# A change to a kernel

A Trainium2 kernel in raw Bass. Each change is traced through the code before it is run; then its result is given, and at the end why.

## The inputs

From the reference program:

~~~python
D_MODEL = 2048
BATCH = 1
SEQ = 256
DEPTH = 2
N_EVEN = (DEPTH + 1) // 2
N_ODD = DEPTH // 2
N_MEM = 256
RMS_EPS = 1e-6
D_FF = 4 * D_MODEL
DN_HEADS = 8
DN_HEAD_DIM = 128
DN_WIDTH = DN_HEADS * DN_HEAD_DIM
DN_CONV = 3
DN_CHUNK = 64
SC_WIDTH = D_MODEL - DN_WIDTH
SC_CONV = 3
EV_IN = 4 * DN_WIDTH + 4 * DN_HEADS + 3 * SC_WIDTH
EV_OUT = DN_WIDTH + SC_WIDTH
DSA_PATTERNS = ((128, 1), (512, 4), (2048, 16))
DSA_GROUPS = len(DSA_PATTERNS)
DSA_HEADS_PER_GROUP = 4
DSA_HEAD_DIM = 128
DSA_HEADS = DSA_GROUPS * DSA_HEADS_PER_GROUP
DSA_QKV = DSA_HEADS * DSA_HEAD_DIM
DSA_OUT = DSA_HEADS_PER_GROUP * DSA_HEAD_DIM
REL_BUCKETS = 32
REL_MAX_DIST = 1024
NEG_INF = -1e30
RW_HEADS = 8
RW_HEAD_DIM = 64
RW_WIDTH = RW_HEADS * RW_HEAD_DIM
RW_DECAY_LORA = 64
RW_AAA_LORA = 64
RW_GATE_LORA = 128
RW_SPLITS = (RW_WIDTH, RW_WIDTH, RW_WIDTH, RW_DECAY_LORA, RW_DECAY_LORA, RW_AAA_LORA, RW_AAA_LORA, RW_GATE_LORA)
RW_IN = sum(RW_SPLITS)
RW_GN_EPS = 64e-5
XA_HEADS = 4
~~~

The reference program's inputs, by name, type and shape:

~~~text
x: float32 [1, 256, 2048]
mem: float32 [1, 256, 2048]
rel_bias: float32 [32, 12]
norm_mix: float32 [2, 2048]
norm_xattn: float32 [2, 2048]
norm_mem: float32 [2, 2048]
norm_ffn: float32 [2, 2048]
xa_wq: float32 [2, 2048, 512]
xa_wk: float32 [2, 2048, 512]
xa_wv: float32 [2, 2048, 512]
xa_wo: float32 [2, 512, 2048]
xa_qn: float32 [2, 128]
xa_kn: float32 [2, 128]
ffn_w1: float32 [2, 2048, 8192]
ffn_w2: float32 [2, 8192, 2048]
ev_w_in: float32 [1, 2048, 7200]
ev_w_out: float32 [1, 2048, 2048]
dn_conv: float32 [1, 3072, 3]
dn_a_log: float32 [1, 2, 8]
dn_dt_bias: float32 [1, 2, 8]
dn_norm: float32 [1, 128]
sc_conv: float32 [1, 1024, 3]
od_w_in: float32 [1, 2048, 6528]
od_w_out: float32 [1, 1024, 2048]
ca_qn: float32 [1, 128]
ca_kn: float32 [1, 128]
rw_mu: float32 [1, 1920]
rw_w0: float32 [1, 2, 512]
rw_w2: float32 [1, 2, 64, 512]
rw_a0: float32 [1, 2, 512]
rw_a2: float32 [1, 2, 64, 512]
rw_g2: float32 [1, 128, 512]
rw_k_k: float32 [1, 512]
rw_k_a: float32 [1, 512]
rw_r_k: float32 [1, 8, 64]
rw_ln_w: float32 [1, 512]
rw_ln_b: float32 [1, 512]
~~~

## The kernel

This version passes the check below. Parts that the changes do not touch are left out, as marked.

~~~python
from contextlib import ExitStack
import concourse.bass as bass
from concourse import mybir
P = 128
D = 2048
S = 256
NT = S // P
KD = D // P
RAW = 4
SPLIT = 4
AHEAD = SPLIT
UNIT = 1024
# ... lines 13 to 21 left out
MULT, ADD, SUB, MAX = ALU.mult, ALU.add, ALU.subtract, ALU.max
# ... lines 23 to 34 left out
RW_W = RW_H * RW_N
RW_F = RW_W // P
# ... lines 37 to 40 left out
LEVELS = 7
# ... lines 42 to 52 left out
    at, chunk, unit = {}, 0, 0
    for name, chunks, units in GEMMS:
        at[name] = (chunk, unit)
# ... lines 56 to 71 left out
    at, n = {}, 0
    for name, width in table:
        at[name] = slice(n, n + width)
# ... lines 75 to 78 left out
        self.engine, self.sem, self.n = engine, sem, 0
# ... lines 80 to 83 left out
def build(nc, x_in, mem_in, stream, small, wide, masks, bias_table, rel_bias, bias_line, bias_rows, x_out):
# ... lines 85 to 89 left out
    with ctx:
        def sem(name):
            return ctx.enter_context(nc.semaphore(name))
        at = [1152]
# ... lines 94 to 124 left out
        aux = bank[4:]
# ... lines 126 to 135 left out
        def W(at, *shape):
            return view(work, at, *shape)
        def H(at, *shape):
            return view(hwork, at, *shape)
        def R(at, *shape):
            return view(rwork, at, *shape)
        def four(ap):
            return ap[:, :].rearrange("p (m n) -> p m n", n=P)
        def const_of(name, i, width=P):
            return const[:, C[name].start + i * width:C[name].start + (i + 1) * width]
        ident = const[:, C["ident"]]
# ... lines 147 to 166 left out
        s_xo, s_xoh, s_xoT = sem("s_xo"), sem("s_xoh"), sem("s_xoT")
        s_uh, s_u = sem("s_uh"), sem("s_u")
        s_ysp, s_abw = sem("s_ysp"), sem("s_abw")
        s_gqk = sem("s_gqk")
# ... lines 171 to 176 stand in the diff
        s_dss, s_cum, s_cumv, s_dms, s_dsd, s_dE, s_stats = (
            sem(n) for n in ("s_dss", "s_cum", "s_cumv", "s_dms", "s_dsd", "s_dE", "s_stats"))
        s_pre, s_diff, s_D, s_eg, s_AT, s_qtg, s_vb = (
            sem(n) for n in ("s_pre", "s_diff", "s_D", "s_eg", "s_AT", "s_qtg", "s_vb"))
# ... lines 181 to 192 left out
        s_wide, s_rw, s_rtanh, s_rwm, s_rlw0, s_lw, s_rgm, s_rgs, s_ram, s_ra, s_rvt, s_rv = (
            sem(n) for n in ("s_wide", "s_rw", "s_rtanh", "s_rwm", "s_rlw0", "s_lw", "s_rgm", "s_rgs", "s_ram", "s_ra", "s_rvt", "s_rv"))
# ... lines 195 to 202 left out
        NORM_NO = {name: i for i, name in enumerate(NORMS)}
# ... lines 204 to 224 left out
        def pe_keep_busy(out, n):
            for _ in range(n):
                nc.tensor.matmul(out[:, 0:256], lhsT=ident, rhs=const[:, 0:256], start=True, stop=True)
        def write_hi(act, u, turn=0):
# ... lines 229 to 233 left out
            nc.scalar.activation(split_hi[:, u % SPLIT], raw[:, b % RAW, (u % 2) * UNIT:(u % 2 + 1) * UNIT],
                                 ACT.Copy).then_inc(s_hi, 1)
        def write_lo(dve, u, turn=0):
            b = u // 2
            dve.wait_ge(s_hi, turn * FF_UNITS + (u + 1))
            nc.vector.tensor_tensor(split_lo[:, u % SPLIT], raw[:, b % RAW, (u % 2) * UNIT:(u % 2 + 1) * UNIT],
                                    f32(split_hi[:, u % SPLIT]), SUB).then_inc(s_lo, 1)
# ... lines 241 to 309 left out
        def _(sp):
# ... lines 311 to 318 left out
            sp.dma_start(bias_rows.rearrange("h p n -> p h n"),
                         bias_line.unsqueeze(0).broadcast_to([P, DSA_H, 512])).then_inc(s_bias_out, 16)
# ... lines 321 to 329 left out
        def pe_norm(pe, name, before=()):
            n, e = NORM_NO[name], SCALED.index(name) + 1
            pe.wait_ge(s_xn, e)
            for sem_, value in before:
# ... lines 334 to 434 left out
        def take_row_chunk(act, name, c, dst):
# ... lines 436 to 438 left out
            for t in range(NT):
                nc.scalar.activation(dst(t), banks[t][:, :], ACT.Copy).then_inc(taken, 1)
        def act_memory_root(act, l):
            act.wait_ge(s_mk_ms, l + 1)
            _, mk_ms, mk_sd, _ = mk_st[l]
            nc.scalar.activation(mk_sd, mk_ms, ACT.Sqrt).then_inc(s_mk_sd, 1)
        def act_memory_keys(act, l):
            for b in range(2):
                act.wait_ge(s_mk_tr, 2 * l + b + 1)
                nc.scalar.activation(mem_kT[l][:, 2 * b:2 * b + 2, :], aux[2 + b][:, :].rearrange("p (h s) -> p h s", s=S),
                                     ACT.Copy).then_inc(s_mkT, 1)
        def dve_memory_squares(dve, l):
            mk_ss, mk_ms, _, _ = mk_st[l]
# ... lines 452 to 458 left out
        def dve_memory_keys(dve, l):
            _, _, mk_sd, mk_r = mk_st[l]
# ... lines 461 to 545 left out
        def pt_out(b):
            t, hp = b // 2, b % 2
            dst = xpT[:, :, 2 * hp:2 * hp + 2, t * P:(t + 1) * P].rearrange("p m i s -> p i m s")
            return dst, aux[b][:, :].rearrange("p (i m s) -> p i m s", i=2, s=P)
        def act_out_cross(act, l, out_name):
# ... lines 551 to 611 left out
            for t in range(NT):
                nc.scalar.activation(mem_v[l][:, t, :], banks[t][:, :], ACT.Copy, scale=mm_rs[:, t:t + 1]).then_inc(taken, 1)
            for n, b in enumerate(XB):
# ... lines 615 to 617 left out
                dst, src = pt_out(b)
# ... lines 619 to 621 left out
            for b in range(2):
                act.wait_ge(s_xo, 2 * l + b + 1)
                nc.scalar.activation(oT_hi[:, 2 * b:2 * b + 2, :], aux[b][:, :].rearrange("p (h s) -> p h s", s=S),
                                     ACT.Copy).then_inc(s_xoh, 1)
# ... lines 626 to 634 left out
        def dve_out_cross(dve, l, out_name):
# ... lines 636 to 688 left out
            for n, b in enumerate(XB):
# ... lines 690 to 692 left out
                dst, src = pt_out(b)
                nc.vector.tensor_copy(dst, src).then_inc(s_xpt_d, 1)
            for b in range(2):
                dve.wait_ge(s_xoh, 2 * l + b + 1)
                nc.vector.tensor_tensor(oT_lo[:, 2 * b:2 * b + 2, :], aux[b][:, :].rearrange("p (h s) -> p h s", s=S),
                                        f32(oT_hi[:, 2 * b:2 * b + 2, :]), SUB).then_inc(s_xoT, 1)
# ... lines 699 to 734 left out
        def act_ffn(act, l):
            name = f"ffn{l}"
            hi_upto(act, starts[name][1] + AHEAD)
            def one_turn(turn, last):
                for c in range(FF_CHUNKS):
                    split_in_turn(write_hi, act, l, c, turn, last)
                    if c >= 4:
                        continue
# ... lines 743 to 758 left out
        def dve_ffn(dve, l):
            name = f"ffn{l}"
            lo_upto(dve, starts[name][1] + AHEAD)
            def one_turn(turn, last):
                for c in range(FF_CHUNKS):
                    split_in_turn(write_lo, dve, l, c, turn, last)
                    if c < 4:
                        dve.wait_ge(s_uh, turn * 4 + (4 * FF_TURNS * l + c + 1))
                        nc.vector.tensor_tensor(u_lo[:, 4 * c:4 * c + 4, :].rearrange("p k s -> p (k s)"), usq[:, c],
                                                f32(u_hi[:, 4 * c:4 * c + 4, :].rearrange("p k s -> p (k s)")), SUB).then_inc(s_u, 1)
                        continue
                    banks, taken = chunk_banks(name, c)
                    dve.wait_ge(s_used, turn * FF_UNITS + chunk_done(name, c))
                    for t in range(NT):
                        cols = x[:, t, (c - 4) * 512:(c - 3) * 512]
                        nc.vector.scalar_tensor_tensor(out=cols, in0=banks[t][:, :], scalar=linv[:, t:t + 1], in1=cols,
# ... lines 775 to 781 stand in the diff
                return ap.rearrange("p m (n two s) -> p m n two s", two=2, s=size)[:, :, :, int(right)]
            return ap.rearrange("p (n two s) -> p n two s", two=2, s=size)[:, :, int(right)]
        def level_mask(d, level):
            i = C["level"].start + (d * LEVELS + level) * P
            return const[:, i:i + P].unsqueeze(1).broadcast_to([P, 4, P])
        def nth(group, level, d, first=0, count=LEVELS):
            return (group * count + level - first) * 2 + d + 1
        def iv_p_of(group, level, d):
# ... lines 790 to 867 stand in the diff
        yscT = W(10240, 8, S)
        G = 12288
        stage = [W(G + 1032 * i, 4, S + 2) for i in range(2)]
        conv = [W(G + 2064 + 1024 * i, 4, S) for i in range(2)]
        cgate = W(G + 4112, 4, S)
        abT = W(17408, S)[0:32]
        dn_vT = W(6144, DN_H, S)
        q_sq, k_sq = H(0, DN_H, S), H(2048, NT, DN_H, P)
        dn_AT = [R(2048, 2, 4, P), W(G, 2, 4, P)]
        dn_Tt = [R(1024, 2, 4, P), W(G + 2048, 2, 4, P)]
        QKT = [R(0, 2, 4, P), H(0, 2, 4, P)]
# ... lines 879 to 886 stand in the diff
        def stat(at, n=32):
            return st[:, 128 + at:128 + at + n].rearrange("p (t n) -> p t n", t=NT)
        abv, beta, xb, ax, soft, decay_g = stat(0, 64), stat(64), stat(96), stat(128), stat(160), stat(192)
# ... lines 890 to 902 left out
        def pe_even(pe):
# ... lines 904 to 906 left out
            for k in range(KD):
                cols = slice(32 * k, 32 * k + 32)
# ... lines 909 to 915 left out
            for t in range(NT):
                m = nc.tensor.transpose(aux[1][:, 32 * t:32 * t + 32], abT[:, t * P:(t + 1) * P], ident[0:32, 0:32])
# ... lines 918 to 927 left out
            for b in range(8):
                for t in range(NT):
                    for i in range(2):
                        src = (dn_kT, dn_vT)[b // 4][:, 2 * (b % 4) + i, t * P:(t + 1) * P]
                        m = nc.tensor.transpose(bank[b][:, (2 * t + i) * P:(2 * t + i + 1) * P], src, ident)
# ... lines 933 to 935 left out
            for t in range(NT):
                for kind, masks_ in enumerate(((1, 3), (2, 0))):
# ... lines 938 to 954 left out
            for hp in range(DN_GROUPS):
                def between(slot):
                    if hp and slot < 5:
# ... lines 958 to 964 stand in the diff
                if u not in (2, 3):
                    return
                pe.wait_ge(s_y, u - 1)
                for b in range(2 * u - 4, 2 * u - 2):
                    for i in range(2):
                        for t in range(NT):
                            m = nc.tensor.transpose(aux[b][:, (2 * i + t) * P:(2 * i + t + 1) * P],
                                                    y_tok[:, t, 2 * b + i, :], ident)
# ... lines 973 to 980 left out
        def pe_delta_pre(pe, hp, d):
# ... lines 982 to 987 left out
            for i in range(2):
                for t in range(NT):
                    h, cols = 2 * hp + i, slice((2 * i + t) * P, (2 * i + t + 1) * P)
                    tile = slice(t * P, (t + 1) * P)
                    g_col = decay_g[:, t, 8 * d + h:8 * d + h + 1].broadcast_to([P, P])
                    b_col = brk[:, t, 8 * d + h:8 * d + h + 1].broadcast_to([P, P])
                    products = [(b[0], g_col, const_of("causal", 2 * d + 1)), (b[1], b_col, ident)]
# ... lines 995 to 1000 left out
        def pe_delta_tail(pe, hp, step):
            Tt = dn_Tt[hp % 2]
            at = lambda d, i: slice((2 * d + i) * P, (2 * d + i + 1) * P)
            both = [(d, i) for d in range(2) for i in range(2)]
            if step == 0:
                nxt = min(hp + 1, DN_GROUPS - 1)
                pe.wait_ge(s_AT, 2 * nxt + 2)
# ... lines 1008 to 1013 stand in the diff
                m.then_inc(s_vn1, 1)
            elif step == 1:
                pe.wait_ge(s_vn1s, hp + 1)
# ... lines 1017 to 1026 left out
            elif step == 3:
                pe.wait_ge(s_R, hp + 1)
                for d, i in both:
                    m = nc.tensor.matmul(bank[3][:, at(d, i)], lhsT=Tt[:, d, 2 * i + 1 - FIRST[d]], rhs=vb2[:, d, i],
# ... lines 1031 to 1044 left out
        def act_even(act):
            nc.scalar.activation(ab_hi[:, :], par[:, Q["ab_w"]], ACT.Copy).then_inc(s_abw, 1)
# ... lines 1047 to 1053 left out
            def silu(c):
                act.wait_ge(s_cv, c + 1)
                dst = (dn_qT, dn_kT, dn_vT)[c // 2][:, 4 * (c % 2):4 * (c % 2) + 4, :]
                nc.scalar.activation(dst, conv[c % 2], ACT.Silu).then_inc(s_silu, 1)
            for c in range(6):
# ... lines 1059 to 1065 left out
                for b in range(2):
                    nc.scalar.activation(stage[c % 2][:, 2 * b:2 * b + 2, 1:S + 1],
                                         banks[b][:, :].rearrange("p (h s) -> p h s", s=S), ACT.Copy).then_inc(taken, 1)
# ... lines 1069 to 1077 left out
            for half in range(2):
# ... lines 1079 to 1084 left out
                for b in range(2):
                    nc.scalar.activation(cgate[:, 2 * b:2 * b + 2, :], banks[b][:, :].rearrange("p (h s) -> p h s", s=S),
                                         ACT.Copy).then_inc(taken, 1)
# ... lines 1088 to 1091 left out
            for b in range(4):
                act.wait_ge(s_kvt, b + 1)
                dst = dn_k.rearrange("p t (h e) -> p t h e", e=P)[:, :, 2 * b:2 * b + 2, :]
                nc.scalar.activation(dst, bank[b][:, :].rearrange("p (t h e) -> p t h e", t=NT, e=P),
                                     ACT.Copy).then_inc(s_kv_a, 1)
# ... lines 1097 to 1102 left out
            for hp in range(DN_GROUPS):
                def between(level):
# ... lines 1105 to 1114 left out
            for b in range(4):
                nc.scalar.activation(hT_hi[:, 8 + 2 * b:10 + 2 * b, :], yscT[:, 2 * b:2 * b + 2, :], ACT.Copy).then_inc(s_ysp, 1)
# ... lines 1117 to 1120 left out
            for b in range(4):
                act.wait_ge(s_yt, b + 1)
                nc.scalar.activation(hT_hi[:, 2 * b:2 * b + 2, :], aux[b][:, :].rearrange("p (h s) -> p h s", s=S),
                                     ACT.Copy).then_inc(s_ysp, 1)
# ... lines 1125 to 1132 left out
        def act_delta_tail(act, hp, steps):
            for step in steps:
                ready, src, dst, done = ((s_vn1, 0, vn1, s_vn1s), (s_S, 1, S1, s_Ss), (s_vn2, 3, vn2, s_vn2s))[step]
                act.wait_ge(ready, hp + 1)
                nc.scalar.activation(dst.rearrange("p d i e -> p (d i) e"), four(bank[src]), ACT.Copy).then_inc(done, 1)
# ... lines 1138 to 1152 left out
        def dve_even(dve):
# ... lines 1154 to 1158 left out
            nc.vector.tensor_tensor(ab_lo[:, :], par[:, Q["ab_w"]], f32(ab_hi[:, :]), SUB).then_inc(s_abw, 1)
# ... lines 1160 to 1171 left out
            for c in range(6):
                _, taken = chunk_banks("ev_qkv", c)
# ... lines 1174 to 1212 left out
            for b in range(4):
                dst = dn_v.rearrange("p t (h e) -> p t h e", e=P)[:, :, 2 * b:2 * b + 2, :]
                nc.vector.tensor_copy(dst, bank[4 + b][:, :].rearrange("p (t h e) -> p t h e", t=NT, e=P)).then_inc(s_kv_d, 1)
# ... lines 1216 to 1237 left out
            for hp in range(DN_GROUPS):
                def between(level):
# ... lines 1240 to 1251 left out
            for b in range(4):
                dve.wait_ge(s_ysp, b + 1)
                nc.vector.tensor_tensor(hT_lo[:, 8 + 2 * b:10 + 2 * b, :], yscT[:, 2 * b:2 * b + 2, :],
                                        f32(hT_hi[:, 8 + 2 * b:10 + 2 * b, :]), SUB).then_inc(s_yT, 1)
# ... lines 1256 to 1268 left out
            for b in range(4):
                dve.wait_ge(s_ysp, b + 5)
                nc.vector.tensor_tensor(hT_lo[:, 2 * b:2 * b + 2, :], aux[b][:, :].rearrange("p (h s) -> p h s", s=S),
                                        f32(hT_hi[:, 2 * b:2 * b + 2, :]), SUB).then_inc(s_yT, 1)
# ... lines 1273 to 1275 left out
        def dve_delta_diff(dve, hp, d):
            b = pre_banks(hp, d)
            dve.wait_ge(s_pre, 2 * hp + d + 1)
            for m, t, j, _ in each_of(hp, d):
                i_ = nc.vector.scalar_tensor_tensor(out=Dm[:, d, m], in0=b[0][:, m * P:(m + 1) * P],
                                                    scalar=cum[:, t, j:j + 1], in1=const_of("neg", d), op0=SUB, op1=ADD)
            i_.then_inc(s_diff, 1)
        def dve_delta_masks(dve, hp, d):
            b = pre_banks(hp, d)
            dve.wait_ge(s_D, 2 * hp + d + 1)
            dve_step(nc.vector.tensor_tensor(DB[:, d], Dm[:, d], four(b[1]), MULT))
            for m, t, _, kh in each_of(hp, d):
                nc.vector.scalar_tensor_tensor(out=QKT[hp % 2][:, d, m], in0=bank[3][:, m * P:(m + 1) * P],
                                               scalar=dn_rn[:, t, kh:kh + 1], in1=Dm[:, d, m], op0=MULT, op1=MULT)
            for m, t, _, kh in each_of(hp, d):
                i_ = nc.vector.scalar_tensor_tensor(out=dn_AT[hp % 2][:, d, m], in0=bank[2][:, m * P:(m + 1) * P],
# ... lines 1292 to 1303 left out
        def dve_delta_out(dve, hp):
# ... lines 1305 to 1311 left out
            own = slice(2 * hp, 2 * hp + 2)
            dve_step(nc.vector.tensor_tensor(o_sq, o_tok[:, :, own, :], o_tok[:, :, own, :], MULT))
            dve_step(nc.vector.reduce_sum(o_ss.rearrange("p (t h) -> p t h", t=NT)[:, :, own], o_sq, AX_X))
        def pool_delta_values(pool, hp):
            if hp:
                pool.wait_ge(s_o, hp)
            for d in range(2):
                t1, t2 = FIRST[d], 1 - FIRST[d]
                for dst, src, t, w in ((vb1, dn_v, t1, beta), (vb2, dn_v, t2, beta), (kd1, dn_k, t1, kds)):
                    v = src[:, t, 2 * hp * P:(2 * hp + 2) * P].rearrange("p (i e) -> p i e", e=P)
                    m = nc.gpsimd.tensor_tensor(dst[:, d], v, lanes(per_dir(w, t, d, hp), P), MULT)
            m.then_inc(s_vb, 1)
        def pool_delta_pre(pool, hp, d):
            t2 = 1 - FIRST[d]
            pool.wait_ge(s_AT, 2 * hp + d + 1)
            AT = dn_AT[hp % 2]
            for level in range(2):
                pool_inv_mask(pool, hp, [AT[:, 0], AT[:, 1]], dn_inv[hp % 2], level, d)
            pool.wait_ge(s_eg, 2 * hp + d + 1)
            nc.gpsimd.tensor_tensor(qTg[hp % 2][:, d], dn_qT[:, 2 * hp:2 * hp + 2, t2 * P:(t2 + 1) * P], eg[:, d],
# ... lines 1332 to 1342 stand in the diff
                        pool_delta_values(pool, hp)
                if hp + 1 < DN_GROUPS:
                    for d in range(2):
                        pool_delta_pre(pool, hp + 1, d)
# ... lines 1347 to 1360 left out
        def act_bias(act):
            act.dma_start(rel[0:N_BUCKETS], rel_bias).then_inc(s_bt_in, 16)
            act.dma_start(btab, bias_table.rearrange("b (g n) -> b g n", g=DSA_G)).then_inc(s_bt_in, 16)
            for g in range(DSA_G):
                act.wait_ge(s_bias_m, g + 1)
                nc.scalar.activation(brow[:, g, :], aux[g][0:DSA_HG, :], ACT.Copy).then_inc(s_bias_s, 1)
# ... lines 1367 to 1374 left out
        bias, oPT = H(0, NT, DSA_H, S), H(6144, 2, 6, P)
# ... lines 1376 to 1464 left out
        def act_window(act):
            act.wait_ge(s_gqk, 2)
            for c in range(3):
# ... lines 1468 to 1472 left out
                for b in range(2):
                    v = banks[b][:, :].rearrange("p (h s) -> p h s", s=S)
                    nc.scalar.activation(oq_sq[:, c % 2, 2 * b:2 * b + 2, :], v, ACT.Square)
                    nc.scalar.activation(oq[:, 4 * c + 2 * b:4 * c + 2 * b + 2, :], v, ACT.Copy, scale=gca).then_inc(taken, 1)
# ... lines 1477 to 1485 left out
            for c in range(4):
# ... lines 1487 to 1491 left out
                for b in range(2):
                    n = 1 if (c, b) == (3, 1) else 2
                    nc.scalar.activation(rstage[c % 2][:, 2 * b:2 * b + n, 1:S + 1],
                                         banks[b][:, 0:n * S].rearrange("p (h s) -> p h s", s=S), ACT.Copy).then_inc(taken, 1)
# ... lines 1496 to 1502 left out
            for b in range(0, 6, 2):
                act.wait_ge(s_okt, b + 1)
                nc.scalar.activation(okT[:, 2 * b:2 * b + 2, :], aux[b % 4][:, :].rearrange("p (h s) -> p h s", s=S),
                                     ACT.Copy).then_inc(s_okT_a, 1)
# ... lines 1507 to 1514 left out
            for n, (hg, t) in enumerate(ITEMS):
# ... lines 1516 to 1521 left out
                nc.scalar.activation(oPT[:, p, 4:6, :], aux[2 * p + 1][:, 0:256].rearrange("p (m s) -> p m s", s=P),
                                     ACT.Copy).then_inc(s_optT, 1)
# ... lines 1524 to 1526 left out
                nc.scalar.activation(ycT[:, hg, t * P:(t + 1) * P], bank[p][:, 0:P], ACT.Copy).then_inc(s_oyc, 1)
        def dve_window(dve):
# ... lines 1529 to 1587 left out
            for n, (hg, t) in enumerate(ITEMS):
# ... lines 1589 to 1595 left out
                if n >= len(ITEMS) - RW_F:
                    f = n - (len(ITEMS) - RW_F)
# ... lines 1598 to 1605 left out
        rT, krT, vrT, wagT = W(9216, RW_F, S), W(10240, RW_F, S), W(11264, RW_F, S), W(12288, 3, S)
        rstage = [W(13056 + 1032 * i, 4, S + 2) for i in range(2)]
        ln_wb = W(17664, 2, RW_W)
        kk0T, ksqT, kmsT, krsT = (R(1024 * i, RW_F, S) for i in range(4))
        kkT, rv, lw, gout = W(0, RW_F, S), W(1024, NT, RW_W), W(2048, NT, 2, RW_W), W(4096, NT, RW_W)
        kdT, aT = W(5120, 2, RW_F, S), W(7168, 2, RW_F, S)
        wide_w = W(13056, 2560)
        w2, a2, g2, w0 = (wide_w[:, WD[n]] for n in ("w2", "a2", "g2", "w0"))
        rpr = W(16640, RW_F, S)
        MAT = [V(0, 2, 4, 4, P) for V in (R, H)]
        RA = [V(4096, 2, NT, 2, P) for V in (R, H)]
# ... lines 1617 to 1624 stand in the diff
        y_add = mem_kT[1].rearrange("p h s -> p (h s)").rearrange("p (t n) -> p t n", t=NT)
        mid_w, side_w = st[:, 336:351], st[:, 352:367]
        one_ka = st[:, 368:372]
        bon = st[:, 376:392].rearrange("p (t h) -> p t h", t=NT)
# ... lines 1629 to 1632 left out
        def pe_rwkv(pe):
# ... lines 1634 to 1645 left out
            for b in range(2):
                for t in range(NT):
                    for i in range(2):
                        m = nc.tensor.transpose(bank[6 + b][:, (2 * t + i) * P:(2 * t + i + 1) * P],
                                                vrT[:, 2 * b + i, t * P:(t + 1) * P], ident)
                m.then_inc(s_rvt, 1)
# ... lines 1652 to 1664 left out
            for t in range(NT):
                for f in range(RW_F):
# ... lines 1667 to 1677 left out
            for f in range(RW_F):
                def between(slot):
                    if f and slot < 6:
                        pe_rwkv_tail(pe, f - 1, slot)
                    if f + 1 < RW_F and slot == CUM_SLOT:
# ... lines 1683 to 1689 stand in the diff
                pe.wait_ge(s_y, b + 3)
                for i in range(2):
                    for t in range(NT):
                        m = nc.tensor.transpose(aux[b][:, (2 * i + t) * P:(2 * i + t + 1) * P],
                                                Ytok[:, t, (2 * b + i) * P:(2 * b + i + 1) * P], ident)
# ... lines 1695 to 1712 left out
        def pe_rwkv_pairs(pe, f, d):
# ... lines 1714 to 1720 left out
            for t in range(NT):
                for j, lhs in enumerate((btl[f % 2], ktl[f % 2])):
                    for i in range(2):
                        bk = pair_banks(f, d)[2 * i + t]
                        rows = slice(64 * i, 64 * i + 64)
                        m = nc.tensor.matmul(bk[:, j * 256:(j + 1) * 256], lhsT=lhs[rows, d, t, :],
                                             rhs=RA[f % 2][rows, d, t].rearrange("p k s -> p (k s)"), start=True, stop=True)
                        if j:
                            m.then_inc(s_rM, 1)
        def pe_rwkv_tail(pe, f, step):
            Tt, mat, ra = rw_Tt[f % 2], MAT[f % 2], RA[f % 2]
            both = [(d, i) for d in range(2) for i in range(2)]
            at = lambda d, i: slice((2 * d + i) * RW_N, (2 * d + i + 1) * RW_N)
            if step == 0:
                pe.wait_ge(s_rMAT, 8 * min(f + 2, RW_F))
                for d in range(2):
                    for j, src in enumerate((btl[f % 2], ktl[f % 2])):
                        m = nc.tensor.transpose(bank[2][:, (2 * d + j) * P:(2 * d + j + 1) * P], src[:, d, FIRST_T[d], :], ident)
                m.then_inc(s_rbt, 1)
                for d, i in both:
                    t1, h = FIRST_T[d], 2 * f + i
                    m = nc.tensor.matmul(bank[3][:, at(d, i)], lhsT=mat[:, d, 2 * i + t1, 2],
                                         rhs=rv[:, t1, h * RW_N:(h + 1) * RW_N], start=True, stop=True)
# ... lines 1744 to 1749 stand in the diff
                                         start=True, stop=True)
                m.then_inc(s_vn1, 1)
            elif step == 2:
# ... lines 1753 to 1769 left out
            elif step == 4:
                pe.wait_ge(s_R, f + 5)
                for d, i in both:
                    m = nc.tensor.matmul(bank[2][:, at(d, i)], lhsT=Tt[:, d, 2 * i + 1 - FIRST_T[d]], rhs=Z2[:, d, i],
# ... lines 1774 to 1791 left out
        def act_rwkv(act):
            act.dma_start(wide_w, wide[:, 0:2560]).then_inc(s_wide, 16)
            for t in range(NT):
                act.wait_ge(s_rgm, t + 1)
                nc.scalar.activation(gout[:, t, :], bank[4 + t][:, :], ACT.Copy).then_inc(s_rgs, 1)
# ... lines 1797 to 1807 left out
            for f in range(RW_F):
                def between(level):
# ... lines 1810 to 1813 left out
                    if f + 1 == RW_F and level == 4:
                        act.wait_ge(s_o, 4 + RW_F - 1)
                        hi_upto(act, starts["od_out"][1] + AHEAD)
                    if f + 1 == RW_F and level == 5:
                        act.wait_ge(s_oms, RW_F)
# ... lines 1819 to 1822 left out
            act.wait_ge(s_o, 4 + RW_F)
            for b in range(2):
                nc.scalar.activation(hT_hi[:, 2 * b:2 * b + 2, :], ycT[:, 2 * b:2 * b + 2, :], ACT.Copy).then_inc(s_ysp, 1)
            for b in range(2):
                if b:
                    act.wait_ge(s_oms, RW_F + 1)
                    nc.scalar.activation(norm_of(gsd, 3, 1), norm_of(gms, 3, 1), ACT.Sqrt).then_inc(s_osd, 1)
                act.wait_ge(s_yt, b + 5)
                nc.scalar.activation(hT_hi[:, 4 + 2 * b:6 + 2 * b, :], aux[b][:, :].rearrange("p (h s) -> p h s", s=S),
                                     ACT.Copy).then_inc(s_ysp, 1)
# ... lines 1833 to 1839 left out
        def act_rwkv_tail(act, f, level):
            c4 = lambda v: v.rearrange("p d i e -> p (d i e)")
            if level == 1:
                act.wait_ge(s_rbt, f + 1)
                nc.scalar.activation(BK.rearrange("p d k c -> p (d k) c"), four(bank[2]), ACT.Copy).then_inc(s_rBK, 1)
                act.wait_ge(s_rz1, f + 1)
                nc.scalar.activation(c4(Z1), bank[3][:, 0:256], ACT.Copy).then_inc(s_rz1s, 1)
            ready, src, dst, scale, done = ((s_vn1, 3, U1, -1.0, s_vn1s), (s_kS, 3, Z2, 1.0, s_R),
                                            (s_vn2, 2, U2, -1.0, s_vn2s))[level - 1]
            act.wait_ge(ready, f + 5)
            nc.scalar.activation(c4(dst), bank[src][:, 0:256], ACT.Copy, scale=scale).then_inc(done, 1)
# ... lines 1851 to 1862 left out
        def dve_rwkv(dve):
# ... lines 1864 to 1870 left out
            for b in range(2):
                dve.wait_ge(s_rvt, b + 1)
# ... lines 1873 to 1895 left out
            for f in range(RW_F):
                def between(level):
# ... lines 1898 to 1910 left out
            for b in range(2):
                dve.wait_ge(s_ysp, b + 9)
                nc.vector.tensor_tensor(hT_lo[:, 2 * b:2 * b + 2, :], ycT[:, 2 * b:2 * b + 2, :],
                                        f32(hT_hi[:, 2 * b:2 * b + 2, :]), SUB).then_inc(s_yT, 1)
            dve_rwkv_out(dve, RW_F - 1)
            dve_rwkv_norm(dve, 3, 1, 3)
            for b in range(2):
                dve.wait_ge(s_ysp, b + 11)
                nc.vector.tensor_tensor(hT_lo[:, 4 + 2 * b:6 + 2 * b, :], aux[b][:, :].rearrange("p (h s) -> p h s", s=S),
                                        f32(hT_hi[:, 4 + 2 * b:6 + 2 * b, :]), SUB).then_inc(s_yT, 1)
# ... lines 1921 to 1931 left out
        def dve_rwkv_pairs(dve, f, d):
            for n, m_ in enumerate((0, 2, 1, 3)):
                dve.wait_ge(s_rM, 8 * f + 4 * d + n + 1)
                i0 = C["causal"].start + 256 * d
                mask = const[:, i0:i0 + 256].unsqueeze(1).broadcast_to([P, 2, 256])
                nc.vector.tensor_tensor(MAT[f % 2][:, d, m_].rearrange("p (two k) s -> p two (k s)", two=2),
                                        pair_banks(f, d)[m_][:, :].rearrange("p (two k) -> p two k", two=2),
                                        mask, MULT).then_inc(s_rMAT, 1)
# ... lines 1940 to 1945 left out
        def dve_rwkv_out(dve, f):
# ... lines 1947 to 1953 left out
            dve_step(nc.vector.tensor_tensor(y, y, wide_of(gmean, f, 1), SUB))
# ... lines 1955 to 1959 left out
        def wide_of(v, f, n):
            return norm_of(v, f, n).unsqueeze(3).broadcast_to([P, NT, 2 * n, RW_N])
        def y_heads(v, f, n):
            return v[:, :, f * P:(f + n) * P].rearrange("p t (h e) -> p t h e", e=RW_N)
        def dve_rwkv_norm(dve, f, n, root):
            dve.wait_ge(s_osd, root)
            dve.wait_ge(s_gnw, 1)
            y, own = y_heads(Ytok, f, n), slice(f * P, (f + n) * P)
# ... lines 1968 to 1976 left out
        def pool_norm_weights(pool, step):
            row = lambda j: ln_wb[:, j].unsqueeze(1).broadcast_to([P, NT, RW_W])
# ... lines 1979 to 1989 left out
                pool_step(nc.gpsimd.tensor_tensor(y_add, y_add, gout, MULT))
            else:
                nc.gpsimd.tensor_tensor(gout, gout, row(0), MULT).then_inc(s_gnw, 1)
# ... lines 1993 to 1998 stand in the diff
            pool_rwkv_pre(pool, 0)
            for f in range(RW_F):
                AT = [MAT[f % 2][:, d, :, 0, :] for d in range(2)]
                for d in range(2):
# ... lines 2003 to 2010 stand in the diff
                    if f < 2 and level in (2, 3):
                        pool_norm_weights(pool, 2 * f + level - 2)
            pool.wait_ge(iv_t, nth(7, LEVELS - 1, 1))
# ... lines 2014 to 2023 left out
        def after(name):
            return starts[name][0] + dict((n, c) for n, c, _ in GEMMS)[name]
        @block.tensor
        def _(pe):
# ... lines 2028 to 2031 left out
            pe_norm(pe, "mix0", before=[(s_bias_s, DSA_G)])
# ... lines 2033 to 2036 left out
            pe_norm(pe, "mix1", before=[(s_xoT, 2)])
# ... lines 2038 to 2040 left out
        def _(act):
# ... lines 2042 to 2053 left out
        def _(dve):
# ... lines 2055 to 2066 left out
        def _(pool):
# ... lines 2068 to 2074 left out
    at, n = columns(CONST_COLS)
# ... lines 2076 to 2078 left out
    level = np.zeros((P, 2, LEVELS, P), np.float32)
# ... lines 2080 to 2106 left out
def kernel(**inputs):
# ... lines 2108 to 2128 left out
    starts, _, n_units = gemm_starts()
# ... lines 2130 to 2136 left out
    for name, _, _ in GEMMS:
        u = starts[name][1]
        if name.startswith("ffn"):
# ... lines 2140 to 2144 left out
            got = np.concatenate(parts)
        elif name in ("ev_qkv", "ev_sc", "od_q", "od_rw", "xa_q0", "xa_q1"):
            got = column_units(matrices[name])
        else:
            got = row_units(matrices[name])
# ... lines 2150 to 2152 left out
    rows = lambda v: np.broadcast_to(v.reshape(1, -1), (P, v.size))
    at, n = columns(PARAM_COLS)
# ... lines 2155 to 2170 left out
    at, n = columns(WIDE_COLS)
# ... lines 2172 to 2191 left out
~~~

## The check

Each version is built for the chip and then run in the instruction-level simulator with its race detector on. The run must end, and the outputs must be finite and agree with the reference within bounds. A version can fail by a data race, a semaphore race, a deadlock, NaN or inf, wrong values, a read of memory that it has not written, or a refusal by the build. The simulator fills memory that was never written with NaN and refuses most reads of bytes that still belong to an earlier tile.

## Change 1, to the kernel above

~~~diff
--- before.py
+++ after.py
@@ -171,6 +171,7 @@
         s_out = sem("s_out")
         iv_mt = [sem("iv_mt0"), sem("iv_mt1")]
         iv_p, iv_ps, iv_q, iv_t, iv_tt = (sem(n) for n in ("iv_p", "iv_ps", "iv_q", "iv_t", "iv_tt"))
+        iv_f, iv_clear = sem("iv_f"), sem("iv_clear")
         s_ab, s_abv, s_ax, s_sp, s_g = (sem(n) for n in ("s_ab", "s_abv", "s_ax", "s_sp", "s_g"))
         s_cv, s_silu = sem("s_cv"), sem("s_silu")
         s_dsq, s_kvt, s_kv_a, s_kv_d = sem("s_dsq"), sem("s_kvt"), sem("s_kv_a"), sem("s_kv_d")
@@ -775,7 +776,9 @@
                                                        op0=MULT, op1=ADD).then_inc(taken, 1)
             run_turns(dve, l, one_turn)
             next_lo[0] += FF_TURNS * FF_UNITS
-        SMALL = 5
+        SMALL, MASKS, HALF = 5, LEVELS - 1, P // 2
+        HALVES = [slice(0, HALF), slice(HALF, P)]
+        SIDES = [(HALVES[0], HALVES[1]), (HALVES[1], HALVES[0])]
         def side_of(ap, level, right):
             size = 1 << level
             if len(ap.shape) == 3:
@@ -790,78 +793,113 @@
             return nth(group, level, d, 1, LEVELS - 1)
         def pool_inv_mask(pool, group, AT, views, level, d):
             MT = views[3]
-            n = group * LEVELS + level
+            n = group * MASKS + level
             if n >= len(MT):
-                before, its_level = divmod(n - len(MT), LEVELS)
+                before, its_level = divmod(n - len(MT), MASKS)
                 pool.wait_ge(iv_p if its_level else iv_t,
                              iv_p_of(before, its_level, d) if its_level else nth(before, 0, d))
             nc.gpsimd.tensor_tensor(MT[n % len(MT)][:, d], AT[d], level_mask(d, level), MULT).then_inc(iv_mt[d], 1)
-        def pe_inv_level(pe, group, views, level, between):
-            T, Tt, Pm, MT = views
+        def pe_inv_level(pe, group, views, AT, level, between):
+            T, Tt, Pm, MT, _ = views
             for d in range(2):
-                pe.wait_ge(iv_mt[d], group * LEVELS + level + 1)
                 pe.wait_ge(iv_t, nth(group, level - 1, d))
-                for m in range(4):
-                    i = nc.tensor.matmul(aux[d][:, m * P:(m + 1) * P], lhsT=MT[(group * LEVELS + level) % len(MT)][:, d, m],
-                                         rhs=T[:, d, m], start=True, stop=True)
+                if level < MASKS:
+                    pe.wait_ge(iv_mt[d], group * MASKS + level + 1)
+                    mask = MT[(group * MASKS + level) % len(MT)]
+                    for m in range(4):
+                        for rows in HALVES:
+                            i = nc.tensor.matmul(aux[d][rows, m * HALF:(m + 1) * HALF], lhsT=mask[rows, d, m, rows],
+                                                 rhs=T[rows, d, m, :], start=True, stop=True)
+                else:
+                    left, right = SIDES[d]
+                    for m in range(4):
+                        i = nc.tensor.matmul(aux[d][right, m * HALF:(m + 1) * HALF], lhsT=AT[d][left, m, right],
+                                             rhs=T[left, d, m, :], start=True, stop=True)
                 i.then_inc(iv_p, 1)
             between(2 * level - 2)
             for d in range(2):
                 pe.wait_ge(iv_ps, iv_p_of(group, level, d))
-                if level <= SMALL:
-                    pe.wait_ge(iv_tt, nth(group, level - 1, d, 0, SMALL))
+                if level == MASKS:
+                    left, right = SIDES[d]
+                    for m in range(4):
+                        i = nc.tensor.matmul(aux[2 + d][left, m * HALF:(m + 1) * HALF], lhsT=Pm[right, d, m, :],
+                                             rhs=Tt[right, d, m, :], start=True, stop=True)
+                    i.then_inc(iv_q, 1)
+                    continue
+                pe.wait_ge(iv_tt, nth(group, level - 1, d, 0, SMALL))
                 for m in range(4):
-                    for j, (lhsT, rhs, needed) in enumerate((
-                            (Tt[:, d, m], side_of(Pm[:, d, m], level, d == 1), level < LEVELS - 1),
-                            (Pm[:, d, m], side_of(Tt[:, d, m], level, d == 0), level >= SMALL))):
-                        if not needed:
-                            continue
-                        at = (4 * j + m) * 64
-                        out = aux[2 + d][:, at:at + 64].rearrange("p (n s) -> p n s", s=1 << level)
-                        i = nc.tensor.matmul(out, lhsT=lhsT, rhs=rhs, start=True, stop=True)
+                    for j in range(2 if level == SMALL else 1):
+                        for rows in HALVES:
+                            lhsT, rhs = ((Tt[rows, d, m, :], side_of(Pm[rows, d, m], level, d == 1)),
+                                         (Pm[rows, d, m, :], side_of(Tt[rows, d, m], level, d == 0)))[j]
+                            at = (4 * j + m) * 32
+                            out = aux[2 + d][rows, at:at + 32].rearrange("p (n s) -> p n s", s=1 << level)
+                            i = nc.tensor.matmul(out, lhsT=lhsT, rhs=rhs, start=True, stop=True)
                 i.then_inc(iv_q, 1)
             between(2 * level - 1)
-        def pe_inv(pe, group, views, between, busy):
+        def pe_inv(pe, group, views, AT, between, busy):
             if group == 0:
                 pe.wait_ge(s_AT, 1)
             elif group == 4:
                 pe.wait_ge(s_rMAT, 4)
             pe_keep_busy(aux[0] if group else bank[0], busy)
             for level in range(1, LEVELS):
-                pe_inv_level(pe, group, views, level, between)
+                pe_inv_level(pe, group, views, AT, level, between)
         def act_inv(act, group, views, between):
-            Pm = views[2]
+            _, Tt, Pm, _, Tf = views
             for level in range(1, LEVELS):
                 for d in range(2):
                     act.wait_ge(iv_p, iv_p_of(group, level, d))
                     if iv_p_of(group, level, d) > 2:
                         act.wait_ge(iv_q, iv_p_of(group, level, d) - 2)
-                    nc.scalar.activation(Pm[:, d], four(aux[d]), ACT.Copy).then_inc(iv_ps, 1)
+                    rows = SIDES[d][1] if level == MASKS else slice(0, P)
+                    nc.scalar.activation(Pm[rows, d], aux[d][rows, 0:4 * HALF].rearrange("p (m n) -> p m n", n=HALF),
+                                         ACT.Copy).then_inc(iv_ps, 1)
+                if level == MASKS:
+                    for d in range(2):
+                        act.wait_ge(iv_t, nth(group, SMALL, d))
+                        for rows in HALVES:
+                            m = nc.scalar.activation(Tf[rows, d, :, rows], Tt[rows, d], ACT.Copy)
+                    m.then_inc(iv_f, 1)
                 between(level)
         def dve_inv(dve, group, views, between):
-            T, Tt, Pm, MT = views
+            T, Tt, Pm, MT, Tf = views
             flat = lambda v: v.rearrange("p m s -> p (m s)")
             for level in range(LEVELS):
                 for d in range(2):
                     if level == 0:
-                        dve.wait_ge(iv_mt[d], group * LEVELS + 1)
-                        eye = ident.unsqueeze(1).broadcast_to([P, 4, P])
-                        nc.vector.tensor_tensor(Tt[:, d], eye, MT[group * LEVELS % len(MT)][:, d], SUB).then_inc(iv_tt, 1)
+                        dve.wait_ge(iv_mt[d], group * MASKS + 1)
+                        mask = MT[group * MASKS % len(MT)]
+                        if group:
+                            dve.wait_ge(iv_f, group)
+                        for rows in HALVES:
+                            eye = ident[rows, rows].unsqueeze(1).broadcast_to([HALF, 4, HALF])
+                            i = nc.vector.tensor_tensor(Tt[rows, d], eye, mask[rows, d, :, rows], SUB)
+                        i.then_inc(iv_tt, 1)
                         dve.wait_ge(iv_tt, nth(group, 0, d, 0, SMALL))
                         nc.vector.transpose(flat(T[:, d]), flat(Tt[:, d])).then_inc(iv_t, 1)
                         continue
                     dve.wait_ge(iv_q, iv_p_of(group, level, d))
-                    for j, (dst, right, needed) in enumerate(((T, d == 1, level < LEVELS - 1), (Tt, d == 0, level >= SMALL))):
-                        if not needed:
-                            continue
+                    if level == MASKS:
+                        left, right = SIDES[d]
+                        nc.vector.tensor_scalar(Tf[left, d, :, right],
+                                                aux[2 + d][left, 0:4 * HALF].rearrange("p (m n) -> p m n", n=HALF),
+                                                -1.0, None, MULT).then_inc(iv_t, 1)
+                        continue
+                    for j, (dst, right) in enumerate(((T, d == 1), (Tt, d == 0))[:2 if level == SMALL else 1]):
                         v = side_of(dst[:, d], level, right)
-                        got = aux[2 + d][:, j * 256:(j + 1) * 256].rearrange("p (m n s) -> p m n s", m=4, s=1 << level)
+                        got = aux[2 + d][:, j * P:(j + 1) * P].rearrange("p (m n s) -> p m n s", m=4, s=1 << level)
                         i = nc.vector.tensor_tensor(v, v, got, SUB)
                     i.then_inc(iv_t, 1)
                     if level < SMALL:
                         dve.wait_ge(iv_t, nth(group, level, d))
                         nc.vector.transpose(flat(Tt[:, d]), flat(T[:, d])).then_inc(iv_tt, 1)
                 between(level)
+        def pool_clear(Tf):
+            for d in range(2):
+                left, right = SIDES[d]
+                m = nc.gpsimd.memset(Tf[right, d, :, left], 0.0)
+            return m
         dn_qT, dn_kT = W(0, DN_H, S), W(2048, DN_H, S)
         dn_k, dn_v = W(4096, NT, DN_W), W(6144, NT, DN_W)
         gate = W(8192, NT, DN_W)
@@ -879,8 +917,8 @@
         Dm, DB = R(3072, 2, 4, P), R(4096, 2, 4, P)
         qTg = [H(1024, 2, 2, P), H(1536, 2, 2, P)]
         eg, vb1, vb2, kd1, vn1, vn2, S1 = (H(2048 + 512 * i, 2, 2, P) for i in range(7))
-        dn_inv = [(W(G + 1024, 2, 4, P), Tt, W(G + 3072, 2, 4, P), [W(G + 4096, 2, 4, P), W(G + 5120, 2, 4, P), H(6144, 2, 4, P)])
-                  for Tt in dn_Tt]
+        dn_inv = [(W(G + 1024, 2, 4, HALF), W(G + 1536, 2, 4, HALF), W(G + 3072, 2, 4, HALF),
+                   [W(G + 4096, 2, 4, P), W(G + 5120, 2, 4, P), H(6144, 2, 4, P)], Tt) for Tt in dn_Tt]
         o_tok = W(6144, NT, DN_H, P)
         o_sq = H(5632, NT, 2, P)
         y_tok = W(G + 2048, NT, DN_H, P)
@@ -958,7 +996,7 @@
                         pe_delta_tail(pe, hp - 1, slot)
                     if hp + 1 < DN_GROUPS and slot in PRE_SLOT:
                         pe_delta_pre(pe, hp + 1, PRE_SLOT.index(slot))
-                pe_inv(pe, hp, dn_inv[hp % 2], between, 5 if hp else 8)
+                pe_inv(pe, hp, dn_inv[hp % 2], [dn_AT[hp % 2][:, d] for d in range(2)], between, 5 if hp else 8)
             for step in range(5):
                 pe_delta_tail(pe, DN_GROUPS - 1, step)
             def turn_heads(u):
@@ -1008,6 +1046,8 @@
                 pe.wait_ge(s_eg, 2 * nxt + 2)
                 pe.wait_ge(s_vb, hp + 1)
                 pe.wait_ge(iv_t, nth(hp, LEVELS - 1, 1))
+                pe.wait_ge(iv_f, hp + 1)
+                pe.wait_ge(iv_clear, 1)
                 for d, i in both:
                     m = nc.tensor.matmul(bank[0][:, at(d, i)], lhsT=Tt[:, d, 2 * i + FIRST[d]], rhs=vb1[:, d, i],
                                          start=True, stop=True)
@@ -1332,11 +1372,14 @@
                                     MULT).then_inc(s_qtg, 1)
         def pool_even(pool):
             pool.wait_ge(s_stats, 1)
+            for Tf in dn_Tt:
+                m = pool_clear(Tf)
+            m.then_inc(iv_clear, 1)
             for d in range(2):
                 pool_delta_pre(pool, 0, d)
             for hp in range(DN_GROUPS):
                 AT = dn_AT[hp % 2]
-                for level in range(2, LEVELS):
+                for level in range(2, MASKS):
                     for d in range(2):
                         pool_inv_mask(pool, hp, [AT[:, 0], AT[:, 1]], dn_inv[hp % 2], level, d)
                     if level == 4:
@@ -1617,8 +1660,8 @@
         btl, ktl = ([V(at, 2, NT, P) for V in (R, H)] for at in (5120, 5632))
         rw_Tt = [R(6144, 2, 4, P), W(11264, 2, 4, P)]
         Fx, BK = H(6144, 2, NT, 3, P), H(7680, 2, 2, P)
-        rw_inv = [(W(10240, 2, 4, P), Tt, W(12288, 2, 4, P), [W(13312 + 1024 * i, 2, 4, P) for i in range(3)])
-                  for Tt in rw_Tt]
+        rw_inv = [(W(10240, 2, 4, HALF), W(10752, 2, 4, HALF), W(12288, 2, 4, HALF),
+                   [W(13312 + 1024 * i, 2, 4, P) for i in range(3)], Tt) for Tt in rw_Tt]
         Z1, U1, Z2, U2 = (W(16384 + 256 * i, 2, 2, RW_N) for i in range(4))
         SD = W(17408, 2, P)
         Ytok, y_sq = mem_v[0], mem_v[1]
@@ -1683,7 +1726,7 @@
                         pe_rwkv_cum(pe, f + 1)
                     if f + 1 < RW_F and slot in PAIR_SLOT:
                         pe_rwkv_pairs(pe, f + 1, PAIR_SLOT.index(slot))
-                pe_inv(pe, 4 + f, rw_inv[f % 2], between, 8 if f else 4)
+                pe_inv(pe, 4 + f, rw_inv[f % 2], [MAT[f % 2][:, d, :, 0, :] for d in range(2)], between, 8 if f else 4)
             for step in range(6):
                 pe_rwkv_tail(pe, RW_F - 1, step)
             def turn_heads(b):
@@ -1744,6 +1787,8 @@
                 m.then_inc(s_rz1, 1)
             elif step == 1:
                 pe.wait_ge(iv_t, nth(4 + f, LEVELS - 1, 1))
+                pe.wait_ge(iv_f, 5 + f)
+                pe.wait_ge(iv_clear, 2)
                 pe.wait_ge(s_rz1s, f + 1)
                 for d, i in both:
                     m = nc.tensor.matmul(bank[3][:, at(d, i)], lhsT=Tt[:, d, 2 * i + FIRST_T[d]], rhs=Z1[:, d, i],
@@ -1993,6 +2038,10 @@
         def pool_odd(pool):
             pool.wait_ge(s_kk, 1)
             pool.wait_ge(s_kd, 1)
+            pool.wait_ge(s_rvt, 2)
+            for Tf in rw_Tt:
+                m = pool_clear(Tf)
+            m.then_inc(iv_clear, 1)
             for d in range(2):
                 m = nc.gpsimd.tensor_tensor(aT[:, d], aT[:, d], kkT, MULT)
             pool_step(m)
@@ -2003,8 +2052,8 @@
                     pool.wait_ge(s_rMAT, 8 * f + 4 * d + 4)
                     for level in range(2):
                         pool_inv_mask(pool, 4 + f, AT, rw_inv[f % 2], level, d)
-                for level in range(2, LEVELS):
-                    if level == LEVELS - 1 and f + 1 < RW_F:
+                for level in range(2, MASKS):
+                    if level == MASKS - 1 and f + 1 < RW_F:
                         pool_rwkv_pre(pool, f + 1)
                     for d in range(2):
                         pool_inv_mask(pool, 4 + f, AT, rw_inv[f % 2], level, d)
~~~

### Trace

1. The hunks, in order.
- New semaphores `iv_f`, `iv_clear`.
- `MASKS` = 6, `HALF` = 64, `HALVES`, `SIDES`.
- `pool_inv_mask` counts 6 masks a group.
- `pe_inv_level`: half-tile matmuls into `aux[d]` and `aux[2+d]`; level 6 reads `AT` directly.
- `act_inv`: narrower `Pm` copy; `Tt` copied into `Tf`, increments `iv_f`.
- `dve_inv`: level 0 by halves, waits `iv_f`; level 6 writes one block of `Tf`.
- `pool_clear` zeroes the other block of `Tf`.
- `dn_inv`, `rw_inv`: `T`, `Tt`, `Pm` become [P,2,4,64]; `Tf` is `dn_Tt` / `rw_Tt`.
- The tails wait `iv_f` and `iv_clear`.
- `pool_even`, `pool_odd` clear; mask loops end at `MASKS`.

2. Space. `T` = G+1024..1536 and `Tt` = G+1536..2048 fill the old `T`; 10240..11264 likewise. Nothing grows.

3. Counts. Pool makes levels 0, 1 and `range(2, MASKS)`: 6 per group and d. PE waits `group * MASKS + level + 1`: group 0 level 1 gives 2; group 3 level 5 gives 24; group 7 level 5 gives 48. `iv_p`, `iv_ps`, `iv_q` step 12 a group, `iv_t` 14, `iv_tt` 10; `nth(group, 4, d, 0, SMALL)` for group 0, d 1 is 10. `iv_f` steps once a group: waits `hp + 1` (1..4), `5 + f` (5..8), DVE `group`. All are reachable. `pool_rwkv_pre(pool, f + 1)` moves from level 6 to level 5; its waits are left out.

4. Mask slots. n = 3 (group 0, level 3) waits `nth(0, 0, d)`, which follows DVE's read at level 0. n = 6 (group 1, level 0) waits `iv_p_of(0, 3, d)`, the reader of slot 0. n = 47 waits `iv_p_of(7, 2, d)`, slot 2. Each overwrite follows its reader.

5. First matmuls of levels 1 to 5. The loop is `for m in range(4): for rows in HALVES:` with `aux[d][rows, m * HALF:(m + 1) * HALF]`, `lhsT=mask[rows, d, m, rows]`, `rhs=T[rows, d, m, :]`. For m = 0 the first reads partitions 0..63 and writes `aux[0][0:64, 0:64]`; the second reads 64..127 and writes `aux[0][64:128, 0:64]`, with no wait between them. These are row tiles 0 and 64, writing one bank. Do they collide? The Trainium skill, "PSUM — Partial Sum Buffer", quotes the vendor guide: different column tiles may use one bank at once, different row tiles may not, and software must synchronise them. The same page gives the measured error for two row tiles in one bank × quadrant, and finds different quadrants of one bank clean for pairs of engines. Here the outputs are quadrants 0-1 and 2-3, so the measured condition is not met; the vendor's wording is. The old `pe_rwkv_pairs` gives each row half its own bank, `pair_banks(f, d)[2 * i + t]`, but there both halves write all 128 partitions, which is the same-quadrant case. This stays a possible conflict, first at group 0, level 1, repeated in `aux[2 + d]`.

6. Level 6. For d = 0: row tile 0, output `aux[0][64:128]`; then `lhsT=Pm[right]`, row tile 64, output `aux[2][0:64]`. For d = 1 the sides swap, in banks `aux[1]`, `aux[3]`. One row tile per bank; the level-5 writes there are closed by `iv_t` at `nth(group, 5, d)`, which follows `iv_q` and `iv_ps`. ACT copies only `SIDES[d][1]`, the rows written. `Tt[right]` is final by the same `iv_t` wait. In value, `Pm` = `AT`[left,right]ᵀ·T[left], and the output is Pmᵀ·Tt[right], negated into a block that formerly held zero. This equals the old `Tt - got`. `AT` is read by PE with no new wait; it was written before `iv_mt` of that group, which PE has met.

7. `Tf` coverage. ACT writes both diagonal blocks, DVE `Tf[left, d, :, right]`, Pool `Tf[right, d, :, left]`. All four blocks are written. Does the single `iv_f` increment cover four copies? It rides the last ACT copy; the queue is strict FIFO with one destination each, and the increment fires on completion of the last. `iv_clear` rides the last of four memsets; the Trainium skill, "GPSIMD Engine Reference", says an instruction completes when all eight cores are done and each core works in order. The cover holds.

8. `Tt` is now shared by both parities. DVE rewrites it at level 0 after `dve.wait_ge(iv_f, group)`, so ACT's read is over; PE's level-6 read is closed by DVE's own `iv_q` wait. ACT raises `iv_f` before `between(level)`, after its waits on `iv_p` of level 6 and on `iv_q` and `iv_t` of level 5, none of which needs this `iv_f`, so no cycle forms.

9. ACT's write of `Tf` against the tail of group hp-2, same parity. That tail runs in `between(slot)` of group hp-1, before PE's matmuls of group hp, and ACT has waited on `iv_p` of group hp, level 6. Matmuls end in program order, which closes it.

10. The even clear. `dn_Tt[1]` = W(14336..15360) lies over `stage[1]` (to 14352) and `conv[0]` (from 14352); `dn_Tt[0]` = R(1024..2048). Formerly the first write came from DVE much later. Pool now writes after `s_stats >= 1` only. `dn_AT[1]` and `MT` over the same staging area are written later than this. Whether `s_stats` follows the last use of `stage` and `conv`, including the short-convolution chunks at `for half in range(2)`, is in lines left out. Among printed names nothing rewrites the zero block until `y_tok` = W(G+2048), whose first write is left out; `o_tok` is elsewhere.

11. The odd clear. `rw_Tt[1]` = W(11264..12288) is `vrT`. PE's transposes of `vrT` increment `s_rvt` twice, and `pool.wait_ge(s_rvt, 2)` closes that read. `rw_Tt[0]` = R(6144..7168) lies past `kk0T`..`krsT` (0..4096) and `ktl` (5632..6144). Earlier users of those bytes are left out. `iv_clear` reaches 2 only here, after the even increment.

12. Operands. Level 0 subtracts `ident[rows, rows]` and `mask[rows, ...]`, both starting at the same partition. The DVE transpose works on 32×32 blocks of [128, 256], which suits levels below 5. For level 5, `at` runs 0..255 and DVE reads `j * P:(j + 1) * P` as m=4, n=1, s=32, matching `side_of` on width 64. The level-6 `tensor_scalar` and the ACT copies keep input and output on the same partitions. Matmul operands start at 0 or 64 and agree between `lhsT` and `rhs`. `level_mask` restricted to a diagonal half is valid for levels up to 5, whose blocks are at most 64 wide.

13. Weighing. Counts, coverage and values close. No fault is certain on the printed lines. Two risks remain, both races. The first in time is the even clear over `stage[1]` and `conv[0]`, guarded by `pool.wait_ge(s_stats, 1)`, whose place is unseen. The second is step 5: alternating row tiles into one bank without a wait, which breaks the vendor's bank-wide rule but not the measured bank × quadrant rule, since `aux[d][rows, ...]` keeps the halves in separate quadrants. That line is what closes the riskiest access. The forecast is a narrow pass, with a bank conflict as the likeliest failure.

Verdict before the run: it passes the check (chance of passing: 55 in 100).

### Result

The version failed with a data race.

~~~text
RaceCondition: Serialization hazard (Pool instruction with Q7 core 0 writing SBUF partitions 64-79 then Pool instruction with Q7 core 4 writing SBUF partitions 64-79): the earlier instruction is Pool instruction #8 and engine Pool is only synchronized with Pool instructions through #5 when the current instruction issues; two Q7 cores both reading, or both writing, the same 16 SBUF partitions at the same time can corrupt data and hang the Pool engine (seen on trn2 hardware). Make the Pool engine wait for the earlier instruction's completion before it issues the current one.
Earlier instruction:
I-18683 :  PL Memset out=[dt.float32@work_64_set+1243136:[[19200, 64], [128, 4], [1, 64]]] mode=Const constant=0 
Current instruction:
I-18686 :  PL TensorTensor wait:S[s_AT]>=1 out=[dt.float32@work_64_set+16384:[[19200, 128], [1, 512]]] in=[dt.float32@rwork_63_set+2048:[[8192, 128], [1, 512]], dt.float32@const_50_set+128:[[3331, 128], [0, 4], [1, 128]]] op=AluOpType.mult  update:S[iv_mt0]++1
~~~

## Why change 1 failed

Another version passed the same check. Against the failing version:

~~~diff
--- before.py
+++ after.py
@@ -896,10 +896,7 @@
                         nc.vector.transpose(flat(Tt[:, d]), flat(T[:, d])).then_inc(iv_tt, 1)
                 between(level)
         def pool_clear(Tf):
-            for d in range(2):
-                left, right = SIDES[d]
-                m = nc.gpsimd.memset(Tf[right, d, :, left], 0.0)
-            return m
+            return nc.gpsimd.memset(Tf, 0.0)
         dn_qT, dn_kT = W(0, DN_H, S), W(2048, DN_H, S)
         dn_k, dn_v = W(4096, NT, DN_W), W(6144, NT, DN_W)
         gate = W(8192, NT, DN_W)
~~~

`pool_clear` issues `nc.gpsimd.memset(Tf[right, d, :, left], 0.0)`; for d = 0 it covers partitions 64..127. I-18683 starts at 1243136 = 64 × 19200 + 14336, which is `dn_Tt[1]` = W(G + 2048), d = 0. I-18686 is the first `pool_inv_mask`, writing W(G + 4096) on all 128 partitions. By the message, core 0 writes partitions 64-79 for the memset and core 4 writes them for the mask. Between the two Pool waits only on `s_AT`, and only PE waits on `iv_clear`. The bytes differ; the partitions coincide.

The deciding rule comes from the message: two cores writing the same 16 partitions need a completion wait. The message says the harm was seen on trn2.

The repair, `return nc.gpsimd.memset(Tf, 0.0)`, spans all 128 partitions, so core 4 writes 64-79 both times. That removes the condition. The clear in `pool_odd`, followed at once by the `aT` product, likely had the same fault (not run), and the hunk removes it too.

The trace in hindsight. No step compared the memsets with the next Pool instruction. Step 7 came nearest: "an instruction completes when all eight cores are done and each core works in order. The cover holds." That is true of the `iv_clear` increment, on which PE waits, whichever core serves a partition; but the step went no further and passed over that page's warning that consecutive Pool instructions are no barrier between cores. Step 12 checked start partitions for PE, ACT and DVE but not for Pool. The printed code showed the pattern: `Tf[right, d, :, left]` starts at partition 64, `pool_delta_pre` follows with a full-width `tensor_tensor`, and no Pool wait on `iv_clear` lies between.

The counts and offsets in steps 3, 4, 10 and 11 recount correctly. Step 13 was wrong that only two risks remained: the fault that ended the run is not among them, and the bank conflict it called likeliest was not reported. Both risks of step 13 stand in the passing version: the same half-tile matmuls, and a wider clear behind the same `s_stats` wait. The simulator accepted both, which settles nothing about row tiles sharing a bank on the chip.

To carry over. When a change adds a GpSimd instruction on a partition range that starts above 0, check the neighbouring GpSimd instructions that cover those partitions from another start, even on different bytes, and look for a wait by Pool itself on the earlier one's completion.
